# A change to a kernel

A Trainium2 kernel in Tile for eight cores. Each change is traced through the code before it is run; then its result is given, and at the end why.

## The inputs

From the reference program:

~~~python
D_MODEL = 1024
BATCH = 1
SEQ = 1024
DEPTH = 1
POOL_WINDOWS = (2, 4, 8, 16)
POOL_GROUPS = len(POOL_WINDOWS)
POOL_GROUP_DIM = D_MODEL // 8
POOL_WIDTH = POOL_GROUPS * POOL_GROUP_DIM
DN_HEAD_DIM = 128
DN_HEADS = D_MODEL // 128
DN_WIDTH = DN_HEADS * DN_HEAD_DIM
CONV_WIDTH = 4
CHUNK = 64
FFN_HIDDEN = ((8 * D_MODEL // 3) + 127) // 128 * 128
N_SUBLAYERS = 3
RMS_EPS = 1e-6
L2_EPS = 1e-6
MIX_IN_SIZES = (POOL_WIDTH, DN_WIDTH, DN_WIDTH, DN_WIDTH, DN_WIDTH, DN_HEADS, DN_HEADS, D_MODEL, D_MODEL)
MIX_IN_WIDTH = int(sum(MIX_IN_SIZES))
MIX_IN_SPLITS = tuple(int(s) for s in np.cumsum(MIX_IN_SIZES)[:-1])
kernel_name = "hybrid_pool_deltanet_macaron_adaln"
_drawn_inputs = setup_float32
def setup_float32(seed: int = 0) -> dict:
    key = jax.random.key(0)
    ks = jax.random.split(key, 20)
    D, L, F = D_MODEL, DEPTH, FFN_HIDDEN
    def nrm(k, shape, fan_in):
        return jax.random.normal(k, shape, jnp.float32) * fan_in ** -0.5
    x = jax.random.normal(ks[0], (BATCH, SEQ, D), jnp.float32)
    c = jax.random.normal(ks[1], (BATCH, D), jnp.float32)
    ada_w = 0.5 * nrm(ks[2], (L, D, N_SUBLAYERS * 3 * D), D)
    ada_b = 0.01 * jax.random.normal(ks[3], (L, N_SUBLAYERS * 3 * D), jnp.float32)
    norm_g = 1.0 + 0.05 * jax.random.normal(ks[4], (L, N_SUBLAYERS, D), jnp.float32)
    ffn1_w_in = nrm(ks[5], (L, D, 2 * F), D)
    ffn1_w_out = nrm(ks[6], (L, F, D), F)
    ffn2_w_in = nrm(ks[7], (L, D, 2 * F), D)
    ffn2_w_out = nrm(ks[8], (L, F, D), F)
    mix_w_in = nrm(ks[9], (L, D, MIX_IN_WIDTH), D)
    conv_w = nrm(ks[10], (L, CONV_WIDTH, 3 * DN_WIDTH), CONV_WIDTH)
    a_log = jnp.log(jax.random.uniform(ks[11], (L, DN_HEADS), jnp.float32, minval=1.0, maxval=16.0))
    dt = jnp.exp(jax.random.uniform(ks[12], (L, DN_HEADS), jnp.float32,
                                    minval=math.log(1e-3), maxval=math.log(1e-1)))
    dt_bias = dt + jnp.log(-jnp.expm1(-dt))
    dn_norm_g = 1.0 + 0.05 * jax.random.normal(ks[13], (L, DN_HEAD_DIM), jnp.float32)
    pool_w = nrm(ks[14], (L, POOL_GROUPS, POOL_GROUP_DIM, POOL_GROUP_DIM), POOL_GROUP_DIM)
    pool_scale = 1.0 + 0.1 * jax.random.normal(ks[15], (L, POOL_WIDTH), jnp.float32)
    pool_proj = nrm(ks[16], (L, POOL_WIDTH, D), POOL_WIDTH)
    dn_proj = nrm(ks[17], (L, DN_WIDTH, D), DN_WIDTH)
    mix_w_out = nrm(ks[18], (L, D, D), D)
    final_g = 1.0 + 0.05 * jax.random.normal(ks[19], (D,), jnp.float32)
    return {"x": x, "c": c, "ada_w": ada_w, "ada_b": ada_b, "norm_g": norm_g,
            "ffn1_w_in": ffn1_w_in, "ffn1_w_out": ffn1_w_out,
            "ffn2_w_in": ffn2_w_in, "ffn2_w_out": ffn2_w_out,
            "mix_w_in": mix_w_in, "conv_w": conv_w, "a_log": a_log, "dt_bias": dt_bias,
            "dn_norm_g": dn_norm_g, "pool_w": pool_w, "pool_scale": pool_scale,
            "pool_proj": pool_proj, "dn_proj": dn_proj, "mix_w_out": mix_w_out,
            "final_g": final_g}
def setup_float32(seed=0):
    import zlib
    import numpy as np
    out = dict(_drawn_inputs(seed))
    spreads = {}
    factors = {'ada_b': 6.341, 'norm_g': 3.496, 'dn_norm_g': 8.0, 'pool_scale': 3.628}
    for name, (base, spread) in spreads.items():
        noise = np.random.default_rng([zlib.crc32(name.encode()), seed]).standard_normal(out[name].shape)
        drawn = base * np.exp(spread * noise) if base else spread * noise
        out[name] = __import__('jax').numpy.asarray(drawn.astype(out[name].dtype))
    for name, factor in factors.items():
        out[name] = (out[name] * factor).astype(out[name].dtype)
    return out
def setup_inputs():
    return {k: jnp.asarray(v).astype(jnp.bfloat16) for k, v in setup_float32(0).items()}
~~~

## The kernel

This version passes the check below.

~~~python
import numpy as np
import ml_dtypes
from concourse import mybir
import concourse.bass as bass
AF = mybir.ActivationFunctionType
ALU = mybir.AluOpType
BF = mybir.dt.bfloat16
F32 = mybir.dt.float32
AX = mybir.AxisListType
G8 = [list(range(8))]
ALLC = ("core_a", "core_b", "hbm")
T = 1024
D = 1024
TB = 256
NB = T // TB
NT = TB // 128
HS = 352
MT = [(0, 128), (128, 128), (256, 96)]
EPS = 1e-6
def input_shard_spec():
    return {
        "x": (None, None, ALLC),
        "c": (None, ALLC),
        "ada_w": (None, ALLC, None),
        "ffn1_w_out": (None, ALLC, None),
        "ffn2_w_out": (None, ALLC, None),
        "a_log": (None, ALLC),
        "dt_bias": (None, ALLC),
        "pool_proj": (None, None, ALLC),
        "dn_proj": (None, None, ALLC),
        "mix_w_out": (None, None, ALLC),
    }
def _const_bf():
    p = np.arange(128)
    ident = np.eye(128, dtype=np.float32)
    cols = [ident]
    j = p[:, None]
    i = p[None, :]
    for l in range(7):
        m = ((j >> (l + 1)) == (i >> (l + 1))) & (((j >> l) & 1) == 0) & (((i >> l) & 1) == 1)
        cols.append(m.astype(np.float32))
    return np.concatenate(cols, axis=1).astype(ml_dtypes.bfloat16)
def _const_f32():
    p = np.arange(128)
    ident = np.eye(128, dtype=np.float32)
    upper = (p[:, None] <= p[None, :]).astype(np.float32)
    neg = np.where(p[:, None] <= p[None, :], 0.0, -1e30).astype(np.float32)
    return np.concatenate([ident, upper, neg], axis=1)
def _core_table():
    rows = []
    for r in range(8):
        w = 2 ** (1 + r // 2)
        onehot = [1.0 if s == r else 0.0 for s in range(8)]
        cont = [1.0 if w >= 4 else 0.0, 1.0 if w >= 8 else 0.0, 1.0 if w >= 16 else 0.0]
        corr = [w / min(t + 1, w) for t in range(16)]
        rows.append(onehot + cont + [1.0 / w] + corr + [0.0] * 4)
    return np.array(rows, dtype=np.float32)
def kernel(tc, ins, outs):
    nc = tc.nc
    out = outs[0]
    mm = nc.tensor.matmul
    from contextlib import ExitStack
    with ExitStack() as es:
        P1 = es.enter_context(tc.tile_pool(name="const", bufs=1))
        PB = es.enter_context(tc.tile_pool(name="blk", bufs=1))
        PW = es.enter_context(tc.tile_pool(name="work", bufs=2))
        es0 = ExitStack()
        PX = es.enter_context(tc.tile_pool(name="xch", bufs=2))
        P0 = es0.enter_context(tc.tile_pool(name="start", bufs=1))
        PF = es.enter_context(tc.tile_pool(name="pffn", bufs=2, space=bass.MemoryType.PSUM))
        PP = es.enter_context(tc.tile_pool(name="pmix", bufs=2, space=bass.MemoryType.PSUM))
        PS = es.enter_context(tc.tile_pool(name="psml", bufs=2, space=bass.MemoryType.PSUM))
        def ffb():
            return PF.tile([128, 2, 256], F32, name="ffb")
        def ffw():
            return PF.tile([128, 512], F32, name="ffw", tag="ffb")
        def big():
            return PP.tile([128, 512], F32, name="big")
        par = [0]
        def sml():
            return PS.tile([128, 512], F32, name="sml", tag="sml%d" % par[0])
        def smlb():
            return PS.tile([128, 1024], BF, name="smlb", tag="sml%d" % par[0])
        cbf_d = nc.inline_tensor(_const_bf(), name="cbf_d")
        cf_d = nc.inline_tensor(_const_f32(), name="cf_d")
        ct_d = nc.inline_tensor(_core_table(), name="ct_d")
        pid = nc.sync.partition_id()
        MW = TB + 2 * NT
        rows = P0.tile([128, 128], BF, name="rows")
        rows2 = P0.tile([32, 128], BF, name="rows2")
        c1 = P0.tile([1, 128], BF, name="c1")
        idt = P1.tile([128, 128], BF, name="idt")
        cbf = P1.tile([128, 7 * 128], BF, name="cbf")
        cf = P1.tile([128, 3 * 128], F32, name="cf")
        ctab = P1.tile([128, 32], F32, name="ctab")
        adaw = [(P1 if i == 2 else P0).tile([128, n], BF, name="adaw%d" % i) for i, n in enumerate((2048, 4096, 3072))]
        xo = P0.tile([128, 8, 128], BF, name="xo")
        xm = P1.tile([128, NB, MW], BF, name="xm")
        w1i = P1.tile([128, 8, 2, HS], BF, name="w1i")
        w1o = P1.tile([128, 3, 1024], BF, name="w1o", tag="wo")
        w2i = P1.tile([128, 8, 2, HS], BF, name="w2i")
        w2o = [None]
        wm = P1.tile([128, 8, 834], BF, name="wm")
        dnp = P1.tile([128, 8, 128], BF, name="dnp")
        mxo = P1.tile([128, 8, 128], BF, name="mxo")
        ppj = P0.tile([128, 4, 128], BF, name="ppj")
        plw = P0.tile([128, 4, 128], BF, name="plw")
        fgo = P1.tile([128, 128], BF, name="fgo")
        hsc = P0.tile([128, 2], BF, name="hsc")
        SYNC = mybir.DependencyInfo(mybir.DependencyClass.Sync, mybir.DependencyReason.DATA)
        hist = []
        PACE = 3
        sq_ = nc.sync.dma_start
        aq_ = nc.scalar.dma_start
        def ld(out, in_, **kw):
            d = nc.sync.dma_start(out=out, in_=in_, **kw)
            if len(hist) >= PACE:
                tc.add_manual_dep(d.ins, hist[-PACE].ins.name, SYNC, reason="paced load")
            hist.append(d)
        sq_(out=xo[:], in_=ins["x"][0].rearrange("(p t) n -> p t n", p=128))
        aq_(out=c1[:], in_=ins["c"][:, :])
        d_ada0 = aq_(out=adaw[0][:], in_=ins["ada_w"][0][:, 0:2048])
        sq_(out=idt[:], in_=cbf_d[:, 0:128])
        aq_(out=rows[0:72, :], in_=ins["ada_b"][0].rearrange("(a b) -> a b", b=128))
        aq_(out=rows[72:96, :], in_=ins["norm_g"][0].rearrange("s (a b) -> (s a) b", b=128))
        wv = ins["ffn1_w_in"][0].rearrange("(k p) n -> p k n", p=128)
        sq_(out=w1i[:, :, 0, :], in_=wv[:, :, bass.ds(pid * HS, HS)])
        d_w11 = sq_(out=w1i[:, :, 1, :], in_=wv[:, :, bass.ds(pid * HS + 2816, HS)])
        tc.add_manual_dep(d_w11.ins, d_ada0.ins.name, SYNC, reason="paced load")
        def load_wo(dst, src):
            ld(dst[:, 0:2, :], src[0:256, :].rearrange("(m p) n -> p m n", p=128))
            ld(dst[0:96, 2, :], src[256:352, :])
        def loads():
            load_wo(w1o, ins["ffn1_w_out"][0])
            ld(ctab[:], ct_d[bass.ds(pid, 1), :].partition_broadcast(128))
            ld(adaw[1][:, 0:2048], ins["ada_w"][0][:, 2048:4096])
            ld(adaw[1][:, 2048:4096], ins["ada_w"][0][:, 4096:6144])
            for pt in range(3):
                ld(rows2[pt * 4:pt * 4 + 4, :], ins["conv_w"][0][:, bass.ds(pid * 128 + pt * 1024, 128)])
            ld(rows2[12:13, :], ins["dn_norm_g"][:, :])
            ld(rows2[13:17, :], ins["pool_scale"][0].rearrange("(a b) -> a b", b=128))
            mwv = ins["mix_w_in"][0].rearrange("(k p) n -> p k n", p=128)
            ld(wm[:, :, 768:832], mwv[:, :, bass.ds(pid * 64, 64)])
            ld(wm[:, :, 832:833], mwv[:, :, bass.ds(pid + 4608, 1)], allow_slow_non_contiguous=True)
            ld(wm[:, :, 833:834], mwv[:, :, bass.ds(pid + 4616, 1)], allow_slow_non_contiguous=True)
            for q, off in ((1, 1536), (0, 512), (2, 2560), (3, 3584), (4, 4624), (5, 5648)):
                ld(wm[:, :, q * 128:(q + 1) * 128], mwv[:, :, bass.ds(pid * 128 + off, 128)])
            ld(hsc[:, 0:1], ins["a_log"][0:1, 0:1].partition_broadcast(128))
            ld(hsc[:, 1:2], ins["dt_bias"][0:1, 0:1].partition_broadcast(128))
            ld(cf[:], cf_d[:, :])
            ld(cbf[:], cbf_d[:, 128:1024])
            ld(plw[:], ins["pool_w"][0].rearrange("g c d -> c g d"))
            ld(ppj[:], ins["pool_proj"][0].rearrange("(g d) n -> d g n", d=128))
            ld(dnp[:], ins["dn_proj"][0].rearrange("(k p) n -> p k n", p=128))
            ld(mxo[:], ins["mix_w_out"][0].rearrange("(k p) n -> p k n", p=128))
            ld(adaw[2][:], ins["ada_w"][0][:, 6144:9216])
            w2v = ins["ffn2_w_in"][0].rearrange("(k p) n -> p k n", p=128)
            ld(w2i[:, :, 0, :], w2v[:, :, bass.ds(pid * HS, HS)])
            ld(w2i[:, :, 1, :], w2v[:, :, bass.ds(pid * HS + 2816, HS)])
            ld(fgo[:], ins["final_g"][bass.ds(pid * 128, 128)].unsqueeze(0).partition_broadcast(128))
        ident = idt[:]
        def lmask(l):
            return cbf[:, 128 * l:128 * (l + 1)]
        identf = cf[:, 0:128]
        upperf = cf[:, 128:256]
        negm = cf[:, 256:384]
        onesb = P1.tile([128, 128], BF, name="onesb")
        nc.gpsimd.memset(onesb[:], 1.0)
        nhalf = P1.tile([128, 8], F32, name="nhalf")
        nc.gpsimd.memset(nhalf[:], -0.5)
        onerow = P1.tile([128, TB], BF, name="onerow")
        nc.gpsimd.memset(onerow[:], 1.0)
        S = P1.tile([128, 128], BF, name="S")
        nc.gpsimd.memset(S[:], 0.0)
        qkvr = P1.tile([128, 3, T + 4], BF, name="qkvr")
        nc.gpsimd.memset(qkvr[:, :, 0:4], 0.0)
        xpT = P1.tile([66, T + 16], F32, name="xpT")
        nc.gpsimd.memset(xpT[:, 0:16], 0.0)
        def rsq(dst, src):
            nc.gpsimd.tensor_tensor(dst, src, nhalf[:, 0:src.shape[-1]], ALU.pow)
        strm = [None]
        def exchange(dst, src, kind, pat, st=None):
            with tc.collective(replica_groups=G8, shared_outs=[dst], sems=1, stream=strm[0]) as cc:
                (recv,) = cc.sems
                inc = cc.remote_dma_broadcast_einops(dst, src, remote_sem=recv, **{kind: pat})
                cc.wait_inc(recv, inc, acquire=[dst])
                return cc.last_trigger
        evc = [0]
        def evac(dst, src):
            evc[0] += 1
            if evc[0] % 2:
                nc.vector.tensor_copy(dst, src)
            else:
                nc.scalar.activation(dst, src, AF.Copy)
        def silu2(dst, psrc, th):
            nc.scalar.activation(th, psrc, AF.Tanh, scale=0.5)
            nc.vector.scalar_tensor_tensor(dst, th, 1.0, psrc, ALU.add, ALU.mult)
        def send_x(msg, pq, tag):
            sqo = PW.tile([128, TB], BF, name="sqo")
            nc.vector.tensor_tensor(sqo[:], msg[:, 0:TB], msg[:, 0:TB], ALU.mult)
            for tt in range(NT):
                mm(pq[:, tt:tt + 1], lhsT=sqo[:, tt * 128:(tt + 1) * 128], rhs=onesb[:, 0:1], start=True, stop=True)
            nc.vector.tensor_copy(msg[:, TB:MW].bitcast(F32), pq[:, 0:NT])
            xa = (pl[0] if tag == "xb" else PX).tile([128, 8, MW], BF, name=tag)
            exchange(xa[:].bitcast(F32), msg.bitcast(F32), "repeat", "R p f -> S p R f")
            return xa
        pl = [None]
        def rowbcast(vec, idm):
            pb = sml()
            for tt in range(NT):
                mm(pb[:, tt * 128:(tt + 1) * 128], lhsT=vec[:, tt:tt + 1].broadcast_to([128, 128]), rhs=idm, start=True, stop=True)
            return pb
        def norm_mod(xa):
            st = PW.tile([128, NT], F32, name="st")
            sb_ = PW.tile([128, NT], BF, name="stb")
            nc.vector.tensor_reduce(st[:], xa[:, :, TB:MW].bitcast(F32).rearrange("p r t -> p t r"), AX.X, ALU.add)
            nc.gpsimd.tensor_scalar(st[:], st[:], 1.0 / D, EPS, ALU.mult, ALU.add)
            rsq(sb_[:], st[:])
            pb = rowbcast(sb_, ident)
            rb = PW.tile([128, TB], BF, name="rb")
            nc.scalar.activation(rb[:], pb[:, 0:TB], AF.Copy)
            for k4 in range(2):
                ks_ = slice(k4 * 4, k4 * 4 + 4)
                nc.vector.tensor_tensor(xa[:, ks_, 0:TB], xa[:, ks_, 0:TB], rb[:].unsqueeze(1).broadcast_to([128, 4, TB]), ALU.mult)
            return xa
        pxo = PF.tile([128, 8, 128], BF, name="pxo", tag="ffb")
        for t in range(8):
            nc.tensor.transpose(pxo[:, t, :], xo[:, t, :], ident)
        pxv = pxo[:].rearrange("n t (b p) -> n b p t", b=NB)
        xs = []
        for b in range(NB):
            dst = xm[:, b, 0:TB].rearrange("n (p t) -> n p t", t=8)
            evac(dst, pxv[:, b])
        def stage_x(b):
            pq = big()
            xs.append(send_x(xm[:, b, :], pq, "xs"))
            yield
        csil = P1.tile([128, 1], BF, name="csil")
        cth = P0.tile([128, 1], F32, name="cth")
        csf = P0.tile([128, 1], F32, name="csf")
        pc = smlb()
        nc.tensor.transpose(pc[:, 0:1], c1[:], ident[0:1, 0:1])
        silu2(csf[:], pc[:, 0:1], cth[:])
        nc.vector.tensor_scalar(csil[:], csf[:], 0.5, None, ALU.mult)
        def ada_part(aw, lo, hi, nm):
            n = hi - lo
            pa = ffw()
            for j in range(n):
                mm(pa[:, j:j + 1], lhsT=aw[:, j * 128:(j + 1) * 128], rhs=csil[:], start=True, stop=True)
            am = P1.tile([128, n], F32, name="am" + nm)
            nc.vector.tensor_copy(am[:], pa[:, 0:n])
            ar = P1.tile([128, 8, n], F32, name="ar" + nm)
            trig = exchange(ar[:], am[:], "repeat", "R p f -> S p R f")
            return ar, trig
        rowsT = P1.tile([128, 96], F32, name="rowsT")
        mod = P1.tile([128, 72], F32, name="mod")
        gA = P1.tile([128, 3, 8], F32, name="gA")
        def ada_fin(ar, lo, hi):
            nc.vector.tensor_reduce(mod[:, lo:hi], ar[:].rearrange("p r c -> p c r"), AX.X, ALU.add)
            nc.vector.tensor_add(mod[:, lo:hi], mod[:, lo:hi], rowsT[:, lo:hi])
        def mk_gA(s):
            nc.vector.scalar_tensor_tensor(gA[:, s, :], mod[:, s * 24 + 8:s * 24 + 16], 1.0, rowsT[:, 72 + 8 * s:80 + 8 * s], ALU.add, ALU.mult)
        strm[0] = "ada"
        ar0, trig0 = ada_part(adaw[0], 0, 16, "0")
        hist.extend([trig0] * PACE)
        loads()
        prw = smlb()
        nc.tensor.transpose(prw[:, 0:96], rows[0:96, :], ident[0:96, 0:96])
        nc.vector.tensor_copy(rowsT[:], prw[:, 0:96])
        for b in range(2):
            strm[0] = "blk%d" % b
            next(stage_x(b))
        hg = P1.tile([128, 3], F32, name="hg")
        tmp8 = P1.tile([128, 8], F32, name="tmp8")
        shb = P1.tile([128, 3, 8], BF, name="shb")
        dg = P1.tile([128, 2, 128], BF, name="dg")
        def own_gate(s):
            nc.vector.tensor_mul(tmp8[:], mod[:, s * 24 + 16:s * 24 + 24], ctab[:, 0:8])
            nc.vector.tensor_reduce(hg[:, s:s + 1], tmp8[:], AX.X, ALU.add)
            nc.vector.tensor_scalar(hg[:, s:s + 1], hg[:, s:s + 1], 0.5 if s == 1 else 0.25, None, ALU.mult)
        def fold(w, n, s, eng):
            nc.vector.tensor_copy(shb[:, s, :], mod[:, s * 24:s * 24 + 8])
            br = P1.tile([128, n], BF, name="brow%d" % s, tag="brow%d" % (s % 2))
            nc.gpsimd.memset(br[:], 0.0)
            h_ = n // 2
            pb0, pb1 = ffw(), ffw()
            for k in range(8):
                for c0, pb in ((0, pb0), (h_, pb1)):
                    mm(pb[0:1, 0:h_], lhsT=shb[:, s, k:k + 1], rhs=w[:, k, c0:c0 + h_], start=(k == 0), stop=(k == 7))
                eng.tensor_scalar(w[:, k, :], w[:, k, :], gA[:, s, k:k + 1], 0.0, ALU.mult, ALU.add)
            nc.scalar.activation(br[0:1, 0:h_], pb0[0:1, 0:h_], AF.Copy)
            nc.scalar.activation(br[0:1, h_:n], pb1[0:1, 0:h_], AF.Copy)
            return br
        hs = {}
        def run_norm(b):
            strm[0], par[0] = "blk%d" % b, b % 2
            hs[b] = norm_mod(xs[b])
        run_norm(0)
        strm[0] = "ada"
        ada_fin(ar0, 0, 16)
        mk_gA(0)
        brows = [None] * 3
        brows[0] = fold(w1i[:].rearrange("p k u n -> p k (u n)"), 2 * HS, 0, nc.vector)
        r2T = P1.tile([128, 18], F32, name="r2T")
        cdiag = P1.tile([128, 12, 128], BF, name="cdiag")
        wcomb = P1.tile([64, 8, 128], BF, name="wcomb")
        nalog = P1.tile([128, 1], F32, name="nalog")
        dtb = P1.tile([128, 1], F32, name="dtb")
        dng = r2T[:, 17:18]
        def setup_steps():
            ar1, _ = ada_part(adaw[1], 16, 48, "1")
            ada_fin(ar1, 16, 48)
            mk_gA(1)
            own_gate(0)
            own_gate(1)
            nc.vector.tensor_scalar(dg[:, 0, :], ident, hg[:, 0:1], None, ALU.mult)
            yield
            pr2 = smlb()
            nc.tensor.transpose(pr2[:, 0:17], rows2[0:17, :], ident[0:17, 0:17])
            nc.vector.tensor_copy(r2T[:, 0:17], pr2[:, 0:17])
            nc.vector.tensor_scalar(dng, r2T[:, 12:13], 0.5, None, ALU.mult)
            for j in (4, 5, 6, 7, 0, 1, 2, 3, 8, 9, 10, 11):
                nc.gpsimd.tensor_scalar(cdiag[:, j, :], ident, r2T[:, j:j + 1], 0.0, ALU.mult, ALU.add)
            brows[1] = fold(wm[:], 834, 1, nc.vector)
            yield
            for g in range(4):
                nc.vector.tensor_scalar(ppj[:, g, :], ppj[:, g, :], r2T[:, 13 + g:14 + g], None, ALU.mult)
            pwT = P0.tile([128, 4, 128], BF, name="pwT")
            ppw = smlb()
            for g in range(4):
                nc.tensor.transpose(ppw[:, g * 128:(g + 1) * 128], plw[:, g, :], ident)
            nc.vector.tensor_copy(pwT[:].rearrange("p g n -> p (g n)"), ppw[:, 0:512])
            for g2 in range(2):
                pwc = sml()
                for q in range(4):
                    r = g2 * 4 + q
                    mm(pwc[0:64, q * 128:(q + 1) * 128], lhsT=pwT[:, r // 2, (r % 2) * 64:(r % 2) * 64 + 64], rhs=ppj[:, r // 2, :], start=True, stop=True)
                nc.vector.tensor_copy(wcomb[:, g2 * 4:g2 * 4 + 4, :].rearrange("p g n -> p (g n)"), pwc[0:64, :])
            nc.scalar.activation(nalog[:], hsc[:, 0:1], AF.Exp)
            nc.vector.tensor_scalar(nalog[:], nalog[:], -1.0, None, ALU.mult)
            nc.vector.tensor_copy(dtb[:], hsc[:, 1:2])
            es0.close()
            pl[0] = es.enter_context(tc.tile_pool(name="late", bufs=2, reuse_waits="tile"))
            yield
            w2o[0] = P1.tile([128, 3, 1024], BF, name="w2o", tag="wo")
            load_wo(w2o[0], ins["ffn2_w_out"][0])
            ar2, _ = ada_part(adaw[2], 48, 72, "2")
            ada_fin(ar2, 48, 72)
            mk_gA(2)
            own_gate(2)
            nc.vector.tensor_scalar(dg[:, 1, :], ident, hg[:, 2:3], None, ALU.mult)
            brows[2] = fold(w2i[:].rearrange("p k u n -> p k (u n)"), 2 * HS, 2, nc.gpsimd)
            yield
        def ffn_hidden(h, wi, brow):
            act = PW.tile([128, 3, TB], BF, name="act")
            for m, (m0, mn) in enumerate(MT):
                p = ffb()
                for u in range(2):
                    for k in range(8):
                        mm(p[0:mn, u, 0:TB], lhsT=wi[:, k, u, m0:m0 + mn], rhs=h[:, k, 0:TB], start=(k == 0), stop=False)
                    mm(p[0:mn, u, 0:TB], lhsT=brow[:, u * HS + m0:u * HS + m0 + mn], rhs=onerow[:], start=False, stop=True)
                sg = PW.tile([128, TB], F32, name="sg")
                silu2(sg[0:mn, :], p[0:mn, 0, 0:TB], sg[0:mn, :])
                nc.vector.tensor_tensor(act[0:mn, m, :], sg[0:mn, :], p[0:mn, 1, 0:TB], ALU.mult)
                yield
            return act
        def ffn_out(act, wo):
            ai = PW.tile([128, 8, TB], BF, name="a2i")
            for s2 in range(4):
                po = ffb()
                for u in range(2):
                    s_ = s2 * 2 + u
                    for m, (m0, mn) in enumerate(MT):
                        mm(po[:, u, 0:TB], lhsT=wo[0:mn, m, s_ * 128:(s_ + 1) * 128], rhs=act[0:mn, m, :], start=(m == 0), stop=(m == 2))
                if s2 == 1:
                    nc.vector.tensor_copy(ai[:, s2 * 2:s2 * 2 + 2, :], po[:])
                else:
                    nc.scalar.activation(ai[:, s2 * 2:s2 * 2 + 2, :], po[:], AF.Copy)
                if s2 % 2:
                    yield
            ao = PW.tile([128, 8, TB], BF, name="a2o")
            exchange(ao[:], ai[:], "rearrange", "R p S f -> S p R f")
            return ao
        BX, DX, MX, MX1 = {}, {}, {}, {}
        S_state = [S]
        ra, rb_ = {}, {}
        def stage_b1(b):
            t0 = b * TB
            P_ = "%d" % (b % 2)
            x1, xa = ra[b]
            h = norm_mod(xa)
            yield
            bm = brows[1]
            PL = pl[0]
            def proj(c0, rows_):
                p = big()
                for k in range(8):
                    mm(p[0:rows_, 0:TB], lhsT=wm[:, k, c0:c0 + rows_], rhs=h[:, k, 0:TB], start=(k == 0), stop=False)
                mm(p[0:rows_, 0:TB], lhsT=bm[:, c0:c0 + rows_], rhs=onerow[:], start=False, stop=True)
                return p
            px = proj(768, 66)
            nc.vector.tensor_copy(xpT[:, 16 + t0:16 + t0 + TB], px[0:66, 0:TB])
            yield
            pba = sml()
            for tt in range(NT):
                nc.tensor.transpose(pba[:, 2 * tt:2 * tt + 2], xpT[64:66, 16 + t0 + tt * 128:16 + t0 + (tt + 1) * 128], identf[64:66, 64:66])
            sc = PW.tile([128, 16, NT], F32, name="sc", bufs=4)
            pbv = pba[:, 0:2 * NT].rearrange("p (t c) -> p c t", c=2)
            BETA, AX_, SP, GG, RK, RQ, BR, BRR, IRK, EG, EKD, NEK, KD, TMP, QSC, NGC = range(16)
            nc.scalar.activation(sc[:, BETA, :], pbv[:, 0, :], AF.Tanh, scale=0.5)
            nc.vector.tensor_scalar(sc[:, BETA, :], sc[:, BETA, :], 1.0, 0.5, ALU.add, ALU.mult)
            nc.vector.tensor_scalar(sc[:, AX_, :], pbv[:, 1, :], dtb[:, 0:1], None, ALU.add)
            nc.vector.scalar_tensor_tensor(sc[:, TMP, :], sc[:, AX_, :], -1.0, sc[:, AX_, :], ALU.mult, ALU.max)
            nc.scalar.activation(sc[:, SP, :], sc[:, TMP, :], AF.Exp, scale=-1.0)
            nc.scalar.activation(sc[:, SP, :], sc[:, SP, :], AF.Ln, bias=1.0)
            nc.vector.scalar_tensor_tensor(sc[:, SP, :], sc[:, AX_, :], 0.0, sc[:, SP, :], ALU.max, ALU.add)
            nc.vector.tensor_scalar(sc[:, GG, :], sc[:, SP, :], nalog[:, 0:1], None, ALU.mult)
            for q in (1, 0, 2):
                p = proj(q * 128, 128)
                dst = qkvr[:, q, 4 + t0:4 + t0 + TB]
                nc.scalar.activation(dst, p[:, 0:TB], AF.Copy)
                yield
            pR = sml()
            for tt in range(NT):
                mm(pR[:, tt * 128:(tt + 1) * 128], lhsT=sc[:, GG, tt:tt + 1].broadcast_to([128, 128]), rhs=upperf, start=True, stop=True)
            pG = sml()
            mm(pG[:, 0:NT], lhsT=upperf, rhs=sc[:, GG, :], start=True, stop=True)
            nc.vector.tensor_copy(sc[:, NGC, :], pG[:, 0:NT])
            rlast = PW.tile([128, NT], F32, name="rlast")
            nc.vector.tensor_copy(rlast[:], pR[:, 0:TB].rearrange("p (t c) -> p t c", c=128)[:, :, 127])
            nc.vector.tensor_sub(sc[:, EKD, :], rlast[:], sc[:, NGC, :])
            dT = PW.tile([128, TB], F32, name="dT")
            for tt in range(NT):
                nc.vector.scalar_tensor_tensor(dT[:, tt * 128:(tt + 1) * 128], pR[:, tt * 128:(tt + 1) * 128], sc[:, NGC, tt:tt + 1], negm, ALU.subtract, ALU.min)
            DT = PW.tile([128, TB], BF, name="DT")
            eR = PW.tile([128, TB], BF, name="eR")
            eL = PW.tile([128, NT], F32, name="eL", bufs=4)
            nc.scalar.activation(DT[:], dT[:], AF.Exp)
            nc.scalar.activation(eR[:], pR[:, 0:TB], AF.Exp)
            nc.scalar.activation(eL[:], rlast[:], AF.Exp)
            nc.scalar.activation(sc[:, EG, :], sc[:, NGC, :], AF.Exp)
            nc.scalar.activation(sc[:, EKD, :], sc[:, EKD, :], AF.Exp)
            cv = []
            for q in (1, 0, 2):
                p = big()
                for j in range(4):
                    o = t0 + 1 + j
                    mm(p[:, 0:TB], lhsT=cdiag[:, q * 4 + j, :], rhs=qkvr[:, q, o:o + TB], start=(j == 0), stop=(j == 3))
                c_ = PW.tile([128, TB], BF, name="cv%d" % q)
                th = PW.tile([128, TB], F32, name="th")
                silu2(c_[:], p[:, 0:TB], th[:])
                cv.append(c_)
                yield
            ks, qs, vs = cv
            pn = sml()
            for w_, src in ((0, ks), (1, qs)):
                s2 = PW.tile([128, TB], BF, name="s2" + P_)
                nc.vector.tensor_tensor(s2[:], src[:], src[:], ALU.mult)
                for tt in range(NT):
                    mm(pn[:, w_ * NT + tt:w_ * NT + tt + 1], lhsT=s2[:, tt * 128:(tt + 1) * 128], rhs=onesb[:, 0:1], start=True, stop=True)
            n2 = PW.tile([128, 2, NT], F32, name="n2")
            n2f = n2[:].rearrange("p a b -> p (a b)")
            nc.vector.tensor_scalar(n2f, pn[:, 0:2 * NT], 0.25, EPS, ALU.mult, ALU.add)
            rkq = sc[:, RK:RQ + 1, :].rearrange("p a b -> p (a b)")
            rsq(rkq, n2f)
            nc.vector.tensor_mul(sc[:, IRK, :], n2[:, 0, :], sc[:, RK, :])
            nc.vector.tensor_scalar(rkq, rkq, 0.5, None, ALU.mult)
            nc.vector.tensor_mul(sc[:, BR, :], sc[:, BETA, :], sc[:, RK, :])
            nc.vector.tensor_mul(sc[:, BRR, :], sc[:, BR, :], sc[:, RK, :])
            nc.vector.tensor_scalar(sc[:, NEK, :], sc[:, EG, :], -1.0, None, ALU.mult)
            nc.vector.tensor_mul(sc[:, KD, :], sc[:, EKD, :], sc[:, RK, :])
            pz = proj(384, 128)
            zs = PW.tile([128, TB], BF, name="zs", bufs=4)
            th = PW.tile([128, TB], F32, name="th")
            silu2(zs[:], pz[:, 0:TB], th[:])
            yield
            pk = smlb()
            for tt in range(NT):
                nc.tensor.transpose(pk[:, tt * 128:(tt + 1) * 128], ks[:, tt * 128:(tt + 1) * 128], ident)
            pv = smlb()
            for tt in range(NT):
                nc.tensor.transpose(pv[:, tt * 128:(tt + 1) * 128], vs[:, tt * 128:(tt + 1) * 128], ident)
            neK = PW.tile([128, NT, 128], BF, name="neK", bufs=4)
            kdN = PW.tile([128, NT, 128], BF, name="kdN", bufs=4)
            vN = PW.tile([128, NT, 128], BF, name="vN", bufs=4)
            for tt in range(NT):
                sl = slice(tt * 128, (tt + 1) * 128)
                nc.scalar.activation(neK[:, tt, :], pk[:, sl], AF.Copy, scale=sc[:, NEK, tt:tt + 1])
                nc.vector.tensor_scalar(kdN[:, tt, :], pk[:, sl], sc[:, KD, tt:tt + 1], None, ALU.mult)
                nc.vector.tensor_scalar(vN[:, tt, :], pv[:, sl], sc[:, IRK, tt:tt + 1], None, ALU.mult)
            tgs = []
            pg = proj(512, 128)
            tg = PW.tile([128, TB], BF, name="tg4")
            nc.scalar.activation(tg[:], pg[:, 0:TB], AF.Tanh, scale=0.5)
            tgs.append(tg)
            yield
            qd = PW.tile([128, TB], BF, name="qd", bufs=4)
            nc.vector.tensor_tensor(qd[:], qs[:], eR[:], ALU.mult)
            pKK = sml()
            for tt in range(NT):
                sl = slice(tt * 128, (tt + 1) * 128)
                mm(pKK[:, sl], lhsT=ks[:, sl], rhs=ks[:, sl], start=True, stop=True)
            pKQ = sml()
            for tt in range(NT):
                sl = slice(tt * 128, (tt + 1) * 128)
                mm(pKQ[:, sl], lhsT=ks[:, sl], rhs=qs[:, sl], start=True, stop=True)
            Bm = PW.tile([128, NT, 128], BF, name="Bm")
            KQ = PW.tile([128, NT, 128], BF, name="KQ", bufs=4)
            for tt in range(NT):
                sl = slice(tt * 128, (tt + 1) * 128)
                nc.vector.scalar_tensor_tensor(Bm[:, tt, :], pKK[:, sl], sc[:, BRR, tt:tt + 1], DT[:, sl], ALU.mult, ALU.mult)
                nc.vector.scalar_tensor_tensor(KQ[:, tt, :], pKQ[:, sl], sc[:, RK, tt:tt + 1], DT[:, sl], ALU.mult, ALU.mult)
            xw = 16 + TB
            base = xpT[0:64, t0:t0 + xw]
            pa = PB.tile([64, 16 + TB], F32, name="pa")
            pb_ = PB.tile([64, 16 + TB], F32, name="pb_")
            nc.gpsimd.tensor_tensor(pa[:, 1:xw], base[:, 1:xw], base[:, 0:xw - 1], ALU.add)
            nc.vector.scalar_tensor_tensor(pb_[:, 3:xw], pa[:, 1:xw - 2], ctab[0:64, 8:9], pa[:, 3:xw], ALU.mult, ALU.add)
            nc.vector.scalar_tensor_tensor(pa[:, 7:xw], pb_[:, 3:xw - 4], ctab[0:64, 9:10], pb_[:, 7:xw], ALU.mult, ALU.add)
            nc.vector.scalar_tensor_tensor(pb_[:, 15:xw], pa[:, 7:xw - 8], ctab[0:64, 10:11], pa[:, 15:xw], ALU.mult, ALU.add)
            if b == 0:
                nc.gpsimd.tensor_mul(pb_[:, 16:32], pb_[:, 16:32], ctab[0:64, 12:28])
            pld = PW.tile([64, TB], BF, name="pld")
            nc.vector.scalar_tensor_tensor(pld[:], pb_[:, 16:xw], ctab[0:64, 11:12], base[:, 16:xw], ALU.mult, ALU.subtract)
            pall = PX.tile([64, 8, TB], BF, name="pall")
            exchange(pall[:], pld[:], "repeat", "R p f -> S p R f")
            pg = proj(640, 128)
            tg = PW.tile([128, TB], BF, name="tg5", bufs=4)
            nc.scalar.activation(tg[:], pg[:, 0:TB], AF.Tanh, scale=0.5)
            tgs.append(tg)
            BX[b] = (sc, Bm, KQ, neK, kdN, vN, qd, zs, tgs, eL, pall, x1)
            yield
        def stage_d(b):
            P_ = "%d" % (b % 2)
            t0 = b * TB
            PL = pl[0]
            BETA, AX_, SP, GG, RK, RQ, BR, BRR, IRK, EG, EKD, NEK, KD, TMP, QSC, NGC = range(16)
            sc, Bm, KQ, neK, kdN, vN, qd, zs, tgs, eL, pall, x1 = BX[b]
            def maskd(l, eng):
                ml = PW.tile([128, NT, 128], BF, name="ml" + P_)
                eng.tensor_tensor(ml[:], Bm[:], lmask(l).unsqueeze(1).broadcast_to([128, NT, 128]), ALU.mult)
                return ml
            m0_ = maskd(0, nc.vector)
            XY = PW.tile([128, 2, NT, 128], BF, name="XY" + P_)
            nc.vector.tensor_tensor(XY[:, 0], ident.unsqueeze(1).broadcast_to([128, NT, 128]), m0_[:], ALU.subtract)
            pX = smlb()
            for tt in range(NT):
                nc.tensor.transpose(pX[:, tt * 128:(tt + 1) * 128], XY[:, 0, tt, :], ident)
            nc.scalar.activation(XY[:, 1].rearrange("p a b -> p (a b)"), pX[:, 0:TB], AF.Copy)
            yield
            for l in range(1, 7):
                ml = maskd(l, nc.gpsimd)
                pQ = sml()
                for tt in range(NT):
                    mm(pQ[:, tt * 128:(tt + 1) * 128], lhsT=ml[:, tt, :], rhs=XY[:, 1, tt, :], start=True, stop=True)
                Q = PW.tile([128, NT, 128], BF, name="Q" + P_)
                nw = 2 if l < 6 else 1
                pXY = sml()
                mm(pXY[:, 0:nw * TB], lhsT=ident, rhs=XY[:, 0:nw].rearrange("p w a b -> p (w a b)"), start=True, stop=False)
                nc.scalar.activation(Q[:].rearrange("p a b -> p (a b)"), pQ[:, 0:TB], AF.Copy, scale=-1.0)
                nmm = nw * NT
                for i_ in range(nmm):
                    tt = i_ % NT
                    l_, r_ = (Q[:, tt, :], XY[:, 0, tt, :]) if i_ < NT else (XY[:, 0, tt, :], Q[:, tt, :])
                    mm(pXY[:, i_ * 128:(i_ + 1) * 128], lhsT=l_, rhs=r_, start=False, stop=(i_ == nmm - 1))
                XYn = PW.tile([128, 2, NT, 128], BF, name="XY" + P_)
                nc.vector.tensor_copy(XYn[:, 0].rearrange("p a b -> p (a b)"), pXY[:, 0:TB])
                if l < 6:
                    nc.scalar.activation(XYn[:, 1].rearrange("p a b -> p (a b)"), pXY[:, TB:2 * TB], AF.Copy)
                XY = XYn
                yield
            Y = XY[:, 0]
            pW = sml()
            for tt in range(NT):
                mm(pW[:, tt * 128:(tt + 1) * 128], lhsT=neK[:, tt, :], rhs=Y[:, tt, :], start=True, stop=True)
            WT = PW.tile([128, NT, 128], BF, name="WT")
            evac(WT[:].rearrange("p a b -> p (a b)"), pW[:, 0:TB])
            ya = big()
            for r in range(8):
                mm(ya[:, 0:TB], lhsT=wcomb[:, r, :], rhs=pall[:, r, :], start=(r == 0), stop=(r == 7))
            m1 = PW.tile([128, TB], BF, name="m1", bufs=4)
            nc.vector.scalar_tensor_tensor(m1[:], tgs[0][:], 1.0, ya[:, 0:TB], ALU.add, ALU.mult)
            MX1[b] = m1
            yield
            pO = sml()
            Scur = S_state[0]
            for tt in range(NT):
                sl = slice(tt * 128, (tt + 1) * 128)
                pv_ = sml()
                mm(pv_[:, 0:128], lhsT=Y[:, tt, :], rhs=vN[:, tt, :], start=True, stop=False)
                mm(pv_[:, 0:128], lhsT=WT[:, tt, :], rhs=Scur[:], start=False, stop=True)
                vn = PW.tile([128, 128], BF, name="vn" + P_)
                nc.vector.tensor_scalar(vn[:], pv_[:, 0:128], sc[:, BR, tt:tt + 1], None, ALU.mult)
                pS = sml()
                mm(pS[:, 0:128], lhsT=kdN[:, tt, :], rhs=vn[:], start=True, stop=True)
                mm(pO[:, sl], lhsT=Scur[:], rhs=qd[:, sl], start=True, stop=False)
                mm(pO[:, sl], lhsT=vn[:], rhs=KQ[:, tt, :], start=False, stop=True)
                Sn = PW.tile([128, 128], BF, name="Sn" + P_)
                nc.vector.scalar_tensor_tensor(Sn[:], Scur[:], eL[:, tt:tt + 1], pS[:, 0:128], ALU.mult, ALU.add)
                Scur = Sn
                S_state[0] = Scur
                yield
            so = PW.tile([128, TB], BF, name="so")
            nc.scalar.activation(so[:], pO[:, 0:TB], AF.Square)
            pm = sml()
            for tt in range(NT):
                mm(pm[:, tt:tt + 1], lhsT=so[:, tt * 128:(tt + 1) * 128], rhs=onesb[:, 0:1], start=True, stop=True)
            fo = PW.tile([128, NT], F32, name="fo")
            nc.vector.tensor_scalar(sc[:, QSC, :], sc[:, RQ, :], 128.0 ** -0.5, None, ALU.mult)
            nc.vector.tensor_mul(sc[:, TMP, :], sc[:, QSC, :], sc[:, QSC, :])
            nc.vector.tensor_mul(fo[:], sc[:, TMP, :], pm[:, 0:NT])
            nc.gpsimd.tensor_scalar(fo[:], fo[:], 1.0 / 128, EPS, ALU.mult, ALU.add)
            rsq(fo[:], fo[:])
            nc.vector.tensor_mul(fo[:], fo[:], sc[:, QSC, :])
            og = PW.tile([128, TB], BF, name="og")
            nc.vector.scalar_tensor_tensor(og[:], pO[:, 0:TB], dng, zs[:], ALU.mult, ALU.mult)
            pf = rowbcast(fo, identf)
            ogm = PW.tile([128, TB], BF, name="ogm")
            nc.vector.tensor_tensor(ogm[:], og[:], pf[:, 0:TB], ALU.mult)
            oall = PL.tile([128, 8, TB], BF, name="oall")
            exchange(oall[:], ogm[:], "repeat", "R p f -> S p R f")
            DX[b] = oall
            yield
        def stage_m(b):
            PL = pl[0]
            tgs, x1, oall, m1 = BX[b][8], BX[b][11], DX[b], MX1[b]
            yb = big()
            for r in range(8):
                mm(yb[:, 0:TB], lhsT=dnp[:, r, :], rhs=oall[:, r, :], start=(r == 0), stop=(r == 7))
            m2 = PW.tile([128, TB], BF, name="m2")
            nc.vector.scalar_tensor_tensor(m2[:], tgs[1][:], 1.0, yb[:, 0:TB], ALU.add, ALU.mult)
            mg = PW.tile([128, TB], BF, name="mg")
            nc.vector.tensor_add(mg[:], m1[:], m2[:])
            mall = PL.tile([128, 8, TB], BF, name="mall", bufs=1)
            exchange(mall[:], mg[:], "repeat", "R p f -> S p R f")
            MX[b] = mall
            yield
        def stage_x2(b):
            x1, mall = BX[b][11], MX[b]
            px2 = big()
            for r in range(8):
                mm(px2[:, 0:TB], lhsT=mxo[:, r, :], rhs=mall[:, r, :], start=(r == 0), stop=(r == 7))
            x2 = PW.tile([128, MW], BF, name="x2")
            nc.vector.scalar_tensor_tensor(x2[:, 0:TB], px2[:, 0:TB], hg[:, 1:2], x1[:, 0:TB], ALU.mult, ALU.add)
            rb_[b] = (x2, send_x(x2[:], px2[:, TB:TB + NT], "xb"))
            yield
        def stage_a1(b):
            t0 = b * TB
            if b not in hs:
                hs[b] = norm_mod(xs[b])
                yield
            act = yield from ffn_hidden(hs[b], w1i, brows[0])
            if b + 2 < NB:
                strm[0] = "blk%d" % (b + 2)
                next(stage_x(b + 2))
                strm[0] = "blk%d" % b
            A1X[b] = yield from ffn_out(act, w1o)
        A1X = {}
        def stage_a2(b):
            t0 = b * TB
            ao = A1X[b]
            px1 = big()
            for r in range(8):
                mm(px1[:, 0:TB], lhsT=dg[:, 0, :], rhs=ao[:, r, :], start=(r == 0), stop=False)
            mm(px1[:, 0:TB], lhsT=ident, rhs=xm[:, b, 0:TB], start=False, stop=True)
            x1 = PW.tile([128, MW], BF, name="x1", bufs=4)
            evac(x1[:, 0:TB], px1[:, 0:TB])
            ra[b] = (x1, send_x(x1[:], px1[:, TB:TB + NT], "xa"))
            yield
        def stage_c1(b):
            x2, xa2 = rb_[b]
            t0 = b * TB
            h3 = norm_mod(xa2)
            yield
            act = yield from ffn_hidden(h3, w2i, brows[2])
            C1X[b] = yield from ffn_out(act, w2o[0])
        C1X, C2X = {}, {}
        def stage_c2(b):
            x2 = rb_[b][0]
            ao = C1X[b]
            py = big()
            for tt in range(NT):
                sl = slice(tt * 128, (tt + 1) * 128)
                for r in range(8):
                    mm(py[:, sl], lhsT=ao[:, r, sl], rhs=dg[:, 1, :], start=(r == 0), stop=False)
                mm(py[:, sl], lhsT=x2[:, sl], rhs=ident, start=False, stop=True)
            ym = PW.tile([128, MW], BF, name="ym")
            nc.vector.tensor_tensor(ym[:, 0:TB].rearrange("p (t d) -> p t d", d=128), py[:, 0:TB].rearrange("p (t d) -> p t d", d=128), fgo[:].unsqueeze(1).broadcast_to([128, NT, 128]), ALU.mult)
            jk = PW.tile([128, 128], BF, name="jk")
            yss = ym[:, TB:MW].bitcast(F32)
            for tt in range(NT):
                nc.scalar.activation(jk[:], py[:, tt * 128:(tt + 1) * 128], AF.Square, accum_out=yss[:, tt:tt + 1])
            yall = pl[0].tile([128, 8, MW], BF, name="yall", bufs=1)
            exchange(yall[:].bitcast(F32), ym[:].bitcast(F32), "repeat", "R p f -> S p R f")
            C2X[b] = yall
            yield
        def stage_c3(b):
            t0 = b * TB
            yall = C2X[b]
            st = PW.tile([128, NT], F32, name="st")
            nc.vector.tensor_reduce(st[:], yall[:, :, TB:MW].bitcast(F32).rearrange("p r t -> p t r"), AX.X, ALU.add)
            nc.gpsimd.tensor_scalar(st[:], st[:], 1.0 / D, EPS, ALU.mult, ALU.add)
            rsq(st[:], st[:])
            for tt in range(NT):
                fo_ = PW.tile([128, 8, 128], BF, name="fin", bufs=1)
                nc.vector.tensor_scalar(fo_[:], yall[:, :, tt * 128:(tt + 1) * 128], st[:, tt:tt + 1], None, ALU.mult)
                nc.sync.dma_start(out=out[0, t0 + tt * 128:t0 + (tt + 1) * 128, :], in_=fo_[:].rearrange("p r d -> p (r d)"))
            yield
        sgen = setup_steps()
        STG = {"a": stage_a1, "A": stage_a2, "b": stage_b1, "d": stage_d, "m": stage_m, "x": stage_x2, "c": stage_c1, "C": stage_c2, "F": stage_c3}
        def steps(names):
            for o in names.split():
                if o == "s":
                    strm[0], par[0] = "ada", 1
                    next(sgen)
                    yield
                    continue
                b = int(o[1])
                g = STG[o[0]](b)
                while True:
                    strm[0], par[0] = "blk%d" % b, b % 2
                    try:
                        next(g)
                    except StopIteration:
                        break
                    yield
        def run(g, n=10 ** 6):
            for _ in range(n):
                if next(g, 0) == 0:
                    return False
            return True
        def weave(d0, d1, fill, per):
            g0, g1, gf = steps(d0), steps(d1), steps(fill)
            i = 0
            live = True
            while live:
                live = next(g0, 0) != 0
                if i >= 2:
                    live = (next(g1, 0) != 0) or live
                i += 1
                run(gf, per)
            run(gf)
        run(steps("a0 s a1 A0 a2 A1 s s b0 b1"))
        weave("d0", "d1", "a3 A2 s b2 A3 b3", 2)
        weave("d2", "d3", "m0 m1 x0 x1 c0 c1 C0 C1", 1)
        run(steps("m2 F0 m3 x2 F1 x3 c2 c3 C2 C3 F2 F3"))
~~~

## The check

Each version is built for the chip and then run in the instruction-level simulator with its race detector on. The run must end, and the outputs must be finite and agree with the reference within bounds. A version can fail by a data race, a semaphore race, a deadlock, NaN or inf, wrong values, a read of memory that it has not written, or a refusal by the build. The simulator fills memory that was never written with NaN and refuses most reads of bytes that still belong to an earlier tile. Tile gives a tile its slot at its first write; tiles of one tag take their slots in the order in which the code first writes them, while other ready work may be reordered; a deadlock over slots is found when the kernel is built.

## Change 1, to the kernel above

~~~diff
--- before.py
+++ after.py
@@ -85,6 +85,7 @@
         cf_d = nc.inline_tensor(_const_f32(), name="cf_d")
         ct_d = nc.inline_tensor(_core_table(), name="ct_d")
         pid = nc.sync.partition_id()
+        es.enter_context(tc.manual_schedule(engines={mybir.EngineType.PE,mybir.EngineType.Activation,mybir.EngineType.DVE,mybir.EngineType.Pool}))
         MW = TB + 2 * NT
         rows = P0.tile([128, 128], BF, name="rows")
         rows2 = P0.tile([32, 128], BF, name="rows2")
~~~

### Trace

1. The diff has one hunk. It adds `es.enter_context(tc.manual_schedule(engines={PE,Activation,DVE,Pool}))` after `pid`. From there to the closing of `es`, the four compute engines follow the code's own order. SP is not listed. No shape, bank, tag, semaphore or index changes.

2. Is nesting a problem? The context enters `es` after the pools and leaves before them. `es0.close()` and the `late` pool fall inside it, but neither names an engine. No new operand and no new memory appear, so legality and space are untouched.

3. What could break is a place that needs a later instruction on an engine to overtake an earlier one. Data arrows run forward in the code, so only slot waits can point backward: a tile's first write waits for the release of an older tile of its tag, and that tile's readers may be written later. The tags to test are those with few slots whose tiles live across `yield`.

4. Start-up, tag `ffb` (2 slots): `pxo` is evacuated four times before `pa`; `pa` is copied to `am` before `fold` takes `pb0, pb1`; both are read by the two `brow` activations before the next `ffw`. No wait points backward here.

5. Straight-line `b0`, tag `sml0` (2 slots, `bufs=2`): `pR`, `pG` are two live tiles, and both fit. `pn` follows after `pR`'s readers. `pk`, `pv` are again two, as are `pKK`, `pKQ`. With nothing else holding a slot these are fine in code order.

6. Stage d alone: `pO = sml()` gets its slot at its first write, after `pv_` and `pS` of tt=0. `pv_` was released by `vn`, so `pO` takes its slot. For tt=1, `pv_` takes the slot that `Sn` released, and `pS` follows after `vn`. `pO` stays held until `so` and `og`, two yields later. Alone this closes, leaving just one free `sml0` slot.

7. Which code runs during that hold? `weave("d0", "d1", "a3 A2 s b2 A3 b3", 2)` takes two fill steps per trip. Yields of d: 1 for `XY`, 6 for l=1..6, 1 after `m1`, 2 in the tt loop, 1 final, 11 in all. `g0` makes call i+1 at trip i, so tt=0 runs at i=8, tt=1 at i=9, and `so`/`og` at i=10.

8. Fill yields: a3 has 1 (norm, since 3 is not in `hs`) + 3 + 2, steps 1-6; A2 is 7; s is 8; b2 is 9-19 (norm 9, px 10, three projections 11-13, three convolutions 14-16, zs 17, tg 18, last 19). Trip i runs steps 2i+1 and 2i+2. First trip: 1, 2. Trip 4: 9, 10. Trip 8: 17 and 18, both b2, with `par[0] = 0`.

9. So at trip 8 the `sml0` order is `pv_`, `pS`, `pO` (d0), then `pn`, `pk`, `pv` (b2). `pO` holds slot X. `pn` takes Y, freed by `Sn`, and is read by `n2f`. `pk` takes Y. `pv` then needs a slot while X and Y are both occupied.

10. Can X be freed? `pO` still needs d0's tt=1 matmuls, and its readers `so` and `og` are at trip 10. Those PE instructions come after `pv`'s transposes on PE, which now keeps code order. X cannot free first.

11. Can Y be freed? `pk`'s readers are `neK[0]`, `neK[1]` on Activation and `kdN[0]`, `kdN[1]` on DVE. The DVE order is `kdN[0]`, `vN[0]`, `kdN[1]`, `vN[1]`. `vN[0]` reads `pv[:, sl]`, so it waits for `pv`'s transpose; `kdN[1]` stands behind it; `pv` waits for `kdN[1]`. That is a closed cycle. Without the added line, `kdN[1]` is ready work that may pass `vN[0]`, which frees Y.

12. Other places: step 19 at trip 9 has the same shape with `pKK` and `pKQ` (`Bm[0]`, `KQ[0]`, `Bm[1]`) while `pO` is held. `pall` for b2 is written at trip 9 after `pall` of block 0 was read at trip 7. `Bm` and `tg4` of block 0 are also read by trip 7. Those close.

13. Forecast: the fixed order ties `pv`'s slot to `kdN[1]` behind `vN[0]`, with `pO` in the other `sml0` slot. The cycle follows from code order alone and lies over slots, so the build should find it as a deadlock before any value is computed. The remaining doubt is that the body of `manual_schedule` is not printed; its name and engine set are taken to mean code order.

Verdict before the run: it deadlocks (chance of passing: 5 in 100).

### Result

The version deadlocked.

~~~text
concourse.bass_interp.DeadlockException: Deadlock detected!
Tile smlb_1891 (needed by I-1892, InstMatmult from kernel.py::483) is waiting for a slot of tag 'sml0' of pool 'psml' (bufs=2); all of that tag's slots are held by sml_1831, smlb_1888.
If the tiles on a line above must be live at the same time, raise bufs= for their tag or give some of them another tag.
Core 0, ins I-1893, InstMatmult from kernel.py::483 deadlocked waiting for instruction I-1892, InstMatmult from kernel.py::483 to start in instruction I-1893
Core 0, ins I-1899, InstTensorScalarPtr from kernel.py::491 deadlocked waiting for instruction I-1892, InstMatmult from kernel.py::483 to complete in instruction I-1899
Core 0, ins I-1899, InstTensorScalarPtr from kernel.py::491 deadlocked waiting for instruction I-1893, InstMatmult from kernel.py::483 to complete in instruction I-1899
Core 0, ins I-1901, InstTensorScalarPtr from kernel.py::490 deadlocked waiting for instruction I-1899, InstTensorScalarPtr from kernel.py::491 to start in instruction I-1901
Core 0, ins I-1902, InstTensorScalarPtr from kernel.py::491 deadlocked waiting for instruction I-1899, InstTensorScalarPtr from kernel.py::491 to start in instruction I-1902
Core 0, ins I-1902, InstTensorScalarPtr from kernel.py::491 deadlocked waiting for instruction I-1901, InstTensorScalarPtr from kernel.py::490 to start in instruction I-1902
Core 0, ins I-1904, InstMatmult from kernel.py::399 deadlocked waiting for instruction I-1893, InstMatmult from kernel.py::483 to start in instruction I-1904
Core 0, ins I-1905, InstMatmult from kernel.py::399 deadlocked waiting for instruction I-1904, InstMatmult from kernel.py::399 to start in instruction I-1905
Core 0, ins I-1906, InstMatmult from kernel.py:
~~~

## Trying a fix

Step 11 found it: smlb_1891 is pv, smlb_1888 pk, sml_1831 likely pO; I-1899 is vN[0], ahead of kdN[1], I-1901. The message is cut. Step 12 wrongly clears KQ[0] before Bm[1]. Reads must precede the next slot's user; mall and yall, bufs=1, need it too.

~~~diff
--- before.py
+++ after.py
@@ -489,4 +489,6 @@
                 nc.scalar.activation(neK[:, tt, :], pk[:, sl], AF.Copy, scale=sc[:, NEK, tt:tt + 1])
                 nc.vector.tensor_scalar(kdN[:, tt, :], pk[:, sl], sc[:, KD, tt:tt + 1], None, ALU.mult)
+            for tt in range(NT):
+                sl = slice(tt * 128, (tt + 1) * 128)
                 nc.vector.tensor_scalar(vN[:, tt, :], pv[:, sl], sc[:, IRK, tt:tt + 1], None, ALU.mult)
             tgs = []
@@ -511,4 +513,6 @@
                 sl = slice(tt * 128, (tt + 1) * 128)
                 nc.vector.scalar_tensor_tensor(Bm[:, tt, :], pKK[:, sl], sc[:, BRR, tt:tt + 1], DT[:, sl], ALU.mult, ALU.mult)
+            for tt in range(NT):
+                sl = slice(tt * 128, (tt + 1) * 128)
                 nc.vector.scalar_tensor_tensor(KQ[:, tt, :], pKQ[:, sl], sc[:, RK, tt:tt + 1], DT[:, sl], ALU.mult, ALU.mult)
             xw = 16 + TB
@@ -744,4 +748,4 @@
         run(steps("a0 s a1 A0 a2 A1 s s b0 b1"))
         weave("d0", "d1", "a3 A2 s b2 A3 b3", 2)
-        weave("d2", "d3", "m0 m1 x0 x1 c0 c1 C0 C1", 1)
-        run(steps("m2 F0 m3 x2 F1 x3 c2 c3 C2 C3 F2 F3"))
+        weave("d2", "d3", "m0 x0 m1 x1 c0 c1 C0 F0 C1", 1)
+        run(steps("m2 x2 m3 F1 x3 c2 c3 C2 F2 C3 F3"))
~~~

Both kdN reads now free pk before any vN needs pv, and both Bm reads free pKK before pKQ, even while pO is held. Reading mall in x0 before m1, and yall in F0 before C1, removes waits that a Pool-ordered exchange could turn into cycles; blocks 2 and 3 follow suit. No tile or byte is added. The remaining risk is ordering inside the collectives, whose engine is not printed. Chance of passing: 77 in 100.

The patched version passed the check.

The run confirms that the patched order builds and computes correctly in the simulator; it was not run on a chip. The patch cures the fault for the check with `manual_schedule` kept. No run tested the `KQ` loop or the new stage order alone. That `mall` and `yall` "need it too" is unproven: the exchange's engine is not printed. Nor must every read of a tile be written before the next user of its slot: in the patch that passed, the reads of `pk` are still written after the transposes into `pv`. The reorder gives up writing `m1` ahead of `x0` and `C1` ahead of `F0`, and likewise `m3` ahead of `x2` and `C3` ahead of `F2`.

## Why change 1 failed

The deciding rule is the two slots of tag `sml0` plus a fixed order on each engine: while `pO` holds one slot, the read that frees the other must not stand, on its engine, behind a reader of the tile that waits for it. The slot count comes from `bufs=2`, the order from the added `manual_schedule`. Before the change the same lines passed, likely because ready work on DVE could pass an instruction that was still waiting.

On a chip. The build stops while the instructions are being ordered, so no program exists and nothing reaches a chip.

The trace in hindsight. The forecast was right. Step 11 decided it, with steps 7 to 10 supplying the slot holders. The "Those close" of step 12 holds for `pall`, `Bm` and `tg4`, but not for `pKK` and `pKQ`, where under the fixed order the same pattern closes a cycle while `pO` holds the other slot.

Step 13 rested on a guess, that `manual_schedule` means code order, because its body is not printed; the waits "to start" in the message agree with it. The message stops at the first place, so the second was never seen to fail. The patched version mends both, and its pass does not show which of its other order changes was needed.

To carry over. When a change fixes engine order in code that interleaves blocks, list the tiles of each tag still live at every new first write, and, where no slot is free, check that some slot's remaining accesses can all finish without waiting in any way (through engine order, data or another tile's slot, for example) for an access of the tile that needs the slot.
